# A change to a kernel

A Trainium2 kernel in raw Bass. Each change is traced through the code before it is run; then its result is given, and at the end why.

## The inputs

From the reference program:

~~~python
D_MODEL = 1024
BATCH = 1
SEQ = 512
DEPTH = 2
N_MIXERS = 4
NORM_EPS = 1e-6
NEG_INF = -1e30
D_FF = 2816
RET_HEADS = 4
RET_DK = D_MODEL // RET_HEADS
RET_DV = 2 * RET_DK
RET_CHUNK = 128
ROPE_BASE = 10000.0
NSA_HEADS = 16
NSA_GROUPS = 4
NSA_HPG = NSA_HEADS // NSA_GROUPS
NSA_DH = D_MODEL // NSA_HEADS
NSA_CMP_LEN = 32
NSA_CMP_STRIDE = 16
NSA_CMP_HID = 4 * NSA_DH
NSA_SEL_LEN = 64
NSA_N_SEL = 16
NSA_WINDOW = 512
NSA_Q_BLOCK = 32
NSA_FORCE_BONUS = 1e4
SSD_D_INNER = 2 * D_MODEL
SSD_HEADDIM = 64
SSD_HEADS = SSD_D_INNER // SSD_HEADDIM
SSD_GROUPS = 4
SSD_HPG = SSD_HEADS // SSD_GROUPS
SSD_STATE = 128
SSD_CONV = 4
SSD_CONV_DIM = SSD_D_INNER + 2 * SSD_GROUPS * SSD_STATE
SSD_CHUNK = 256
DIL_PATTERN = ((128, 1), (512, 4), (2048, 16))
DIL_HEADS = 8
DIL_DH = D_MODEL // DIL_HEADS
DIL_Q_BLOCK = 128
kernel_name = "hybrid_interleaved_retnet_nsa_ssd_dilated"
~~~

The reference program's inputs, by name, type and shape:

~~~text
x: float32 [1, 512, 1024]
norm_ffn1: float32 [2, 1024]
ffn1_w_in: float32 [2, 1024, 5632]
ffn1_w_out: float32 [2, 2816, 1024]
norm_mix: float32 [2, 1024]
norm_ffn2: float32 [2, 1024]
ffn2_w_in: float32 [2, 1024, 5632]
ffn2_w_out: float32 [2, 2816, 1024]
norm_final: float32 [1024]
ret_w_in: float32 [1, 1024, 6144]
ret_gn_gain: float32 [1, 2048]
ret_w_out: float32 [1, 2048, 1024]
nsa_w_in: float32 [1, 1024, 2608]
nsa_cmp_pos: float32 [1, 2, 32, 64]
nsa_cmp_w1: float32 [1, 2, 2048, 256]
nsa_cmp_w2: float32 [1, 2, 256, 64]
nsa_w_out: float32 [1, 1024, 1024]
ssd_w_in: float32 [0, 1024, 5152]
ssd_conv_w: float32 [0, 4, 3072]
ssd_conv_b: float32 [0, 3072]
ssd_dt_bias: float32 [0, 32]
ssd_a_log: float32 [0, 32]
ssd_d: float32 [0, 32]
ssd_norm: float32 [0, 2048]
ssd_w_out: float32 [0, 2048, 1024]
dil_w_in: float32 [0, 1024, 9216]
dil_w_out: float32 [0, 1024, 1024]
~~~

## The kernel

This version passes the check below. Parts that the changes do not touch are left out, as marked.

~~~python
from contextlib import ExitStack
import numpy as np
import concourse.bass as bass
import concourse.mybir as mybir
F32 = mybir.dt.float32
F32R = mybir.dt.float32r
BF16 = mybir.dt.bfloat16
ACT = mybir.ActivationFunctionType
ALU = mybir.AluOpType
AX_X = mybir.AxisListType.X
ds = bass.ds
P = 128
SEQ = 512
# ... lines 14 to 16 left out
TOK_TILES = SEQ // P
D_TILES = D_MODEL // P
UNIT = 2048
PAIR = 2 * P
FF_PAIRS = D_FF // PAIR
RET_HEADS = 4
RET_DK = D_MODEL // RET_HEADS
RET_DV = 2 * RET_DK
RET_E_TILES = RET_DV // P
RET_K0 = RET_HEADS * RET_DK
RET_V0 = 2 * RET_K0
RET_G0 = RET_V0 + RET_HEADS * RET_DV
# ... lines 29 to 35 left out
N_GATES = 3 * NSA_HEADS
# ... lines 37 to 45 left out
NEG_RAW = -1e30 / NSA_SCALE
SEL_LEN, N_SEL, WINDOW = 64, 16, 512
# ... lines 48 to 54 stand in the diff
N_PHASES = len(PHASE_USES)
FFN_NO = {0: 0, 2: 1, 3: 2, 5: 3}
RET_PHASE, NSA_PHASE = 1, 4
USES0 = [[sum(u[s] for u in PHASE_USES[:ph]) for s in range(3)] for ph in range(N_PHASES)]
OUT0 = [sum(PHASE_OUT[:ph]) for ph in range(N_PHASES + 1)]
OUT_READY0 = [n // D_TILES * (D_TILES - 1) for n in OUT0]
ROW_NORM = [0, 16, 32, 8, 24, 40, 48]
ROW_GN = 56
ROW_POS = 72
N_ROWS = ROW_POS + 2 * CMP_K_TILES
ITEMS = [(pair, ib, par) for pair in range(2) for ib in range(TOK_TILES) for par in range(2)]
N_ITEMS = len(ITEMS)
LATE_ITEMS = 4
BATCHES = [(pair, ib, pars) for pair in range(2) for ib in range(TOK_TILES)
           for pars in (((0, 1),) if ib < 2 else ((0,), (1,)))]
BATCH_OF = [next(b for b, (pair, ib, pars) in enumerate(BATCHES) if (pair, ib) == (i[0], i[1]) and i[2] in pars)
# ... lines 71 to 74 left out
MID_SQUARES = RET_HEADS * RET_E_TILES
WORK = 9472
V_WORDS = TOK_TILES * 2 * NSA_HKV
# ... lines 78 to 83 stand in the diff
    return m + (RET_HEADS if m > RET_PHASE else 0)
def sums_before(m):
    return (D_TILES - 1) * m + ((RET_E_TILES - 1) * RET_HEADS if m > RET_PHASE else 0)
def width(ib):
    return (ib + 1) * P
def build(nc, t):
# ... lines 90 to 94 left out
    with ctx:
        staged = [sb(f"staged{s}", [P, UNIT]) for s in range(3)]
        w_hi_all = sb("w_hi", [P, 3, UNIT], F32R)
        w_lo_all = sb("w_lo", [P, 3, UNIT], F32R)
        w_hi = [w_hi_all[:, s, :] for s in range(3)]
        w_lo = [w_lo_all[:, s, :] for s in range(3)]
        h = sb("h", [P, D_TILES, SEQ])
        u_hi = sb("u_hi", [P, D_TILES, SEQ], F32R)
        u_lo = sb("u_lo", [P, D_TILES, SEQ], F32R)
# ... lines 104 to 120 left out
        cols = sb("cols", [P, N_ROWS])
# ... lines 122 to 150 left out
        decay = area("ret", RET_HEADS * SEQ)
# ... lines 152 to 198 left out
        bank = [banks2[b // 2][:, b % 2, :] for b in range(8)]
        loaded = [sem(f"loaded{s}") for s in range(3)]
        split_hi = [sem(f"split_hi{s}") for s in range(3)]
        split_lo = [sem(f"split_lo{s}") for s in range(3)]
        unit_used = [sem(f"unit_used{s}") for s in range(3)]
# ... lines 204 to 216 left out
        h_added = sem("h_added")
# ... lines 218 to 225 left out
        u_ready = sem("u_ready")
# ... lines 227 to 250 left out
        out_scaled = sem("out_scaled")
# ... lines 252 to 263 left out
        ckv_ready = sem("ckv_ready")
# ... lines 265 to 274 left out
        v_all_ready = sem("v_all_ready")
# ... lines 276 to 314 left out
        def _(sp):
            def load(slot, use, pieces):
                if not isinstance(use, int) or use > 0:
                    sp.wait_ge(split_lo[slot], use)
                for dst, src in pieces:
                    sp.dma_start(dst, src).then_inc(loaded[slot], 16)
# ... lines 321 to 338 left out
            def load_nsa(g, s):
# ... lines 340 to 343 left out
                load(2, s[2] + g, [(out_view(staged[2][:]), nsa_w_out[:, ds(g * 2, 2), :])])
# ... lines 345 to 357 left out
            load(0, 0, [(in_view(staged[0][:]), ffn_w_in[0][:, :, 0:PAIR])])
            load(1, 0, [(in_view(staged[1][:]), ffn_w_in[0][:, :, D_FF:D_FF + PAIR])])
# ... lines 360 to 366 left out
            with sp.Fori(1, FF_PAIRS) as j:
# ... lines 368 to 370 left out
            sp.dma_start(decay, t["c_decay"]).then_inc(ret_loaded, 16)
            with sp.Fori(0, RET_HEADS) as hd:
                load_ret(hd)
            with sp.Fori(0, FF_PAIRS) as j:
                load_ffn(2, j)
            with sp.Fori(0, FF_PAIRS) as j:
                load_ffn(3, j)
            s = USES0[NSA_PHASE]
            for c in range(2):
                load(c, s[c], [(in_view(staged[c][:]),
                                nsa_w_in[:, :, NSA_KV0 + c * NSA_HKV:NSA_KV0 + (c + 1) * NSA_HKV])])
            load(2, s[2], [(staged[2][:, 0:D_TILES * N_GATES].rearrange("p (k c) -> p k c", k=D_TILES),
# ... lines 383 to 389 stand in the diff
                load_nsa(g, [n + first for n, first in zip(s, NSA_FIRST)])
            load_ffn(5, 0, KEY_PIECES)
            with sp.Fori(1, FF_PAIRS) as j:
                load_ffn(5, j)
            for n in range(2 * TOK_TILES):
                half, a = n // TOK_TILES, n % TOK_TILES
                sp.wait_ge(y_copied[a % 2], 2 * half + a // 2 + 1)
                sp.dma_start(t["out"][0, a * P:(a + 1) * P, half * SEQ:(half + 1) * SEQ],
                             x_tok[:, a, half * SEQ:(half + 1) * SEQ]).then_inc(stored, 16)
            sp.wait_ge(stored, 16 * 2 * TOK_TILES)
        def loaded_value(slot, use, group=None):
            if slot == 1 and group is not None:
                return (USES0[NSA_PHASE][1] + NSA_FIRST[1]) * 16 + (group + 1) * (16 * KEY_PIECES)
            return use * 16 + 16
        def item_scores(n):
            pair, ib, par = ITEMS[n]
            at = par * width(ib) if len(BATCHES[BATCH_OF[n]][2]) == 2 else 0
            return banks2[BATCH_OF[n] % 2][:, :, at:at + width(ib)]
        @block.tensor
        def _(pe):
            def products(out, l_hi, l_lo, r_hi, r_lo, first, last):
                pe.matmul(out, l_hi, r_hi, start=first, stop=False)
                pe.matmul(out, l_hi, r_lo, start=False, stop=False)
                return pe.matmul(out, l_lo, r_hi, start=False, stop=last)
            def project_pair(slot, banks, ready, need_u=None, between=None):
                hi, lo = in_view(w_hi[slot]), in_view(w_lo[slot])
                for i, b in enumerate(banks):
                    for k in range(D_TILES):
                        if need_u is not None and i == 0:
                            pe.wait_ge(u_ready, need_u + k + 1)
                        m = products(b, hi[:, k, i * P:(i + 1) * P], lo[:, k, i * P:(i + 1) * P],
                                     u_hi[:, k, :], u_lo[:, k, :], k == 0, k == D_TILES - 1)
# ... lines 422 to 425 left out
                m.then_inc(unit_used[slot], 1)
# ... lines 427 to 441 left out
            def ffn_a(ph, j, need_u=None):
                pe.wait_ge(split_lo[0], USES0[ph][0] + j + 1)
# ... lines 444 to 446 left out
            def ffn_b(ph, j, between=None):
                pe.wait_ge(split_lo[1], USES0[ph][1] + j + 1)
# ... lines 449 to 451 left out
            def out_tiles(tiles, ks):
                hi, lo = out_view(w_hi[2]), out_view(w_lo[2])
                for d, b in tiles:
# ... lines 455 to 457 left out
                    if ks[-1] == 1:
                        m.then_inc(out_ready if d < D_TILES - 1 else unit_used[2], 1)
            def ffn_out(ph, i, last=False):
                f = 2 * FF_PAIRS * FFN_NO[ph]
                before = OUT0[ph] + D_TILES + i * D_TILES
                pe.wait_ge(split_lo[2], USES0[ph][2] + i + 1)
# ... lines 464 to 484 left out
            def retention_head(hd, first=False):
                s = USES0[RET_PHASE]
                pe.wait_ge(split_lo[0], s[0] + hd * 3 + 1)
                if not first:
                    pe.wait_ge(out_scaled, hd * 8 - 2)
                project_pair(0, bank[0:2], qk_ready, need_u=D_TILES * RET_PHASE if first else None)
                pe.wait_ge(split_lo[1], s[1] + hd * 3 + 1)
                if first:
                    norm_sums(RET_PHASE)
                else:
                    pe.wait_ge(out_scaled, hd * 8)
                project_pair(1, bank[2:4], qk_ready, between=(lambda: norm_spread(RET_PHASE)) if first else None)
                if first:
                    pe.wait_ge(rstd_copied, RET_PHASE + 1)
                for n, slot, use in ((0, 2, s[2] + hd * 2), (1, 0, s[0] + hd * 3 + 1)):
                    hi, lo = v_view(w_hi[slot]), v_view(w_lo[slot])
                    pe.wait_ge(split_lo[slot], use + 1)
# ... lines 502 to 508 left out
                    m.then_inc(unit_used[slot], 1)
# ... lines 510 to 516 left out
                for n, slot, use in ((0, 1, s[1] + hd * 3 + 1), (1, 2, s[2] + hd * 2 + 1)):
                    pe.wait_ge(split_lo[slot], use + 1)
# ... lines 519 to 528 left out
                def out(n, tiles):
                    hi, lo = out_view(w_hi[n]), out_view(w_lo[n])
                    for d in tiles:
# ... lines 532 to 535 left out
                        if d == D_TILES - 1:
                            m.then_inc(unit_used[n], 1)
                        elif n == 1:
                            m.then_inc(out_ready, 1)
                pe.wait_ge(split_lo[0], s[0] + hd * 3 + 3)
# ... lines 541 to 546 left out
                pe.wait_ge(split_lo[1], s[1] + hd * 3 + 3)
# ... lines 548 to 553 left out
            def compression():
                s = USES0[NSA_PHASE]
                pe.wait_ge(split_lo[0], s[0] + 1)
                project_pair(0, bank[0:2], ct_ready, need_u=D_TILES * NSA_PHASE)
                norm_sums(NSA_PHASE)
                hi = w_hi[2][:, 0:D_TILES * N_GATES].rearrange("p (k c) -> p k c", k=D_TILES)
                lo = w_lo[2][:, 0:D_TILES * N_GATES].rearrange("p (k c) -> p k c", k=D_TILES)
                pe.wait_ge(split_lo[2], s[2] + 1)
                for k in range(D_TILES):
                    m = products(bank[7][0:N_GATES, :], hi[:, k, :], lo[:, k, :], u_hi[:, k, :], u_lo[:, k, :],
                                 k == 0, k == D_TILES - 1)
                m.then_inc(unit_used[2], 1)
                def after_first():
                    norm_spread(NSA_PHASE)
                    pe.wait_ge(gates_copied, 1)
                    for a in range(TOK_TILES):
                        m = pe.transpose(bank[7][:, a * N_GATES:(a + 1) * N_GATES],
                                         gates_fm[0:N_GATES, a * P:(a + 1) * P], ident[0:N_GATES, 0:N_GATES])
# ... lines 572 to 595 stand in the diff
                    pe.wait_ge(cx_split, 2 * c + half + 1)
                    pe.wait_ge(split_lo[slot], s[slot] + use + 1)
                    for k in range(D_TILES):
                        kk = half * D_TILES + k
                        m = products(bank[4 + c][0:N_WIN, 0:CMP_HID], c_xhi[:, kk, :], c_xlo[:, kk, :], hi[:, k, :],
                                     lo[:, k, :], kk == 0, kk == CMP_K_TILES - 1)
                    m.then_inc(unit_used[slot], 1)
                def turn_hidden(c):
                    pe.wait_ge(chid_silu, c + 1)
                    if c == 1:
                        pe.wait_ge(chid_copied, 1)
                    for m2 in range(2):
# ... lines 608 to 619 stand in the diff
                    m = pe.matmul(bank[7][:, 0:N_WIN], c_w2[:, 0, m2, :], c_hid[:, m2, :], start=m2 == 0, stop=m2 == 1)
                m.then_inc(ckv_ready, 1)
# ... lines 622 to 629 left out
                m.then_inc(ckv_ready, 1)
            def nsa_group(g):
                s = USES0[NSA_PHASE]
                before = OUT0[NSA_PHASE] + D_TILES + g * D_TILES
                hi, lo = key_view(w_hi[1]), key_view(w_lo[1])
                pe.wait_ge(split_lo[1], s[1] + g + (NSA_FIRST[1] + 1))
                pe.wait_ge(v_all_set, TOK_TILES)
                pe.wait_ge(h_added, before - 3)
                for k in range(D_TILES):
                    m = products(bank[0], hi[:, k, :], lo[:, k, :], u_hi[:, k, :], u_lo[:, k, :],
                                 k == 0, k == D_TILES - 1)
                m.then_inc(unit_used[1], 1)
                pe.wait_ge(split_lo[0], s[0] + g + (NSA_FIRST[0] + 1))
# ... lines 643 to 647 left out
                for n in range(8):
# ... lines 649 to 651 left out
                    m = products(bank[4][:, n * 2 * CMP_PAD:(n + 1) * 2 * CMP_PAD].rearrange("p (a n) -> p a n", a=2),
# ... lines 653 to 655 left out
                def scores(b):
# ... lines 657 to 659 left out
                    elif b > 1:
                        last = batch_end(BATCH_OF.index(b - 2))
                        pe.wait_ge(s_exp, g * (2 * N_ITEMS) + 2 * (last + 1))
# ... lines 663 to 671 left out
                def turn(n):
                    pair, ib, par = ITEMS[n]
                    for br in range(2):
                        pe.wait_ge(p_ready, g * (2 * N_ITEMS) + (2 * n + br + 1))
                        if n >= 1:
                            pe.wait_ge(pt_copied[br], g * N_ITEMS + n)
# ... lines 678 to 681 left out
                def values(n):
                    pair, ib, par = ITEMS[n]
                    o = bank[6 + pair][par * NSA_DH:(par + 1) * NSA_DH, ib * P:(ib + 1) * P]
                    for br in range(2):
                        pe.wait_ge(pt_copied[br], g * N_ITEMS + (n + 1))
# ... lines 687 to 701 left out
                for n in range(N_ITEMS + 1):
                    if n < N_ITEMS and n == batch_end(n) and BATCH_OF[n] + 2 < len(BATCHES):
                        scores(BATCH_OF[n] + 2)
# ... lines 705 to 713 left out
                    if n == N_ITEMS // 2 + 1:
# ... lines 715 to 721 left out
                    if n < N_ITEMS:
                        turn(n)
                pe.wait_ge(split_lo[2], s[2] + g + (NSA_FIRST[2] + 1))
# ... lines 725 to 734 left out
            for a in range(TOK_TILES):
                pe.wait_ge(x_loaded[a], 16)
                for d in range(D_TILES):
                    if a == 0 and d == D_TILES - 1:
                        pe.wait_ge(cols_ready, 1)
                    m = pe.transpose(bank[d][:, a * P:(a + 1) * P], x_tok[:, a, d * P:(d + 1) * P], ident[:])
                    if a == TOK_TILES - 1:
# ... lines 742 to 749 stand in the diff
            with pe.Fori(0, NSA_GROUPS) as g:
                nsa_group(g)
# ... lines 752 to 767 left out
        def _(act):
            def split(slot, use, value=None):
                act.wait_ge(loaded[slot], loaded_value(slot, use) if value is None else value)
                if not isinstance(use, int) or use > 0:
                    act.wait_ge(unit_used[slot], use)
                act.activation(w_hi[slot], staged[slot][:], ACT.Copy).then_inc(split_hi[slot], 1)
# ... lines 774 to 782 left out
            def norm_copy(m):
                copy_rstd(norms_before(m), bank[5], rstd_b)
            def norm(m):
                last = m == N_PHASES
                for d in range(D_TILES):
                    gain = cols[:, ROW_NORM[m] + d:ROW_NORM[m] + d + 1]
                    act.wait_ge(h_added, OUT0[m] + d + 1)
                    if d == 0:
                        act.wait_ge(cols_ready, 1)
                    act.activation(y[:, d, :] if last else u_hi[:, d, :], h[:, d, :], ACT.Copy, scale=gain)\
                       .then_inc(y_ready if last else u_hi_ready, 1)
                    if d >= 3:
                        act.wait_ge(sq_summed, sums_before(m) + d - 2)
                    act.activation(sq_sum[:] if d == 0 else sq[:, d % 2, :], h[:, d, :], ACT.Square)\
                       .then_inc(squared, 1)
            def ffn_pair(ph, j, more=True, first=False):
                s, no = USES0[ph], FF_PAIRS * FFN_NO[ph]
                later = ph == N_PHASES - 1
                if first:
                    norm_root(ph)
                    split(0, s[0] + j + 1)
                    norm_copy(ph)
                for i in range(2):
                    act.wait_ge(a_scaled, 2 * no + 1 + i + j * 2)
                    if ph > 0 or not first:
                        act.wait_ge(silu_r_ready, 2 * no - 1 + i + j * 2)
                    act.activation(silu_a[:, i, :], a_scaled_t[:, i, :], ACT.Silu).then_inc(silu_ready, 1)
                if more and not first:
# ... lines 811 to 815 left out
                if more:
                    split(1, s[1] + j + 1, value=(s[1] + 2) * 16 + j * 16 + 16 * (KEY_PIECES - 1) * (NSA_GROUPS + 1) if later else None)
            def ffn(ph):
                ffn_pair(ph, 0, first=True)
                last = ph == N_PHASES - 1
                with act.Fori(1, FF_PAIRS - (1 if last else 0)) as j:
# ... lines 822 to 828 stand in the diff
                        act.wait_ge(rotated, hd * 4 + (2 * n + i + 1))
                        act.activation(r_hi[n][:, i, :], r_g[:, 2 * i, :], ACT.Copy).then_inc(rot_hi, 1)
                split(2, s[2] + hd * 2)
                if first:
                    norm_root(RET_PHASE)
                split(0, s[0] + hd * 3 + 1)
                if first:
                    norm_copy(RET_PHASE)
                rotated_hi(0)
                split(1, s[1] + hd * 3 + 1)
                rotated_hi(1)
                split(2, s[2] + hd * 2 + 1)
                for a in range(TOK_TILES):
                    if a < TOK_TILES - 1:
                        act.wait_ge(v_ready, hd * 3 + a + 1)
                    else:
                        act.wait_ge(unit_used[0], s[0] + hd * 3 + 2)
                    if first and a == 0:
                        act.wait_ge(rstd_ready, RET_PHASE + 1)
                    act.activation(r_v[:, a, :], bank[4 + a], ACT.Copy, scale=rstd[:, a:a + 1]).then_inc(v_copied, 1)
                split(0, s[0] + hd * 3 + 2)
                for e in range(RET_E_TILES):
                    act.wait_ge(g_scaled, hd * 4 + e + 1)
                    act.activation(r_g[:, e, :], r_g[:, e, :], ACT.Silu).then_inc(silu_g_ready, 1)
                    if e == 1:
                        split(1, s[1] + hd * 3 + 2)
                for e in range(RET_E_TILES + 1):
                    if e < RET_E_TILES:
                        act.wait_ge(o_ready, hd * 4 + e + 1)
                        if e == 3:
                            act.wait_ge(sq_summed, 2 * (D_TILES - 1) + 1 + hd * 3)
                        act.activation(sq_sum[:] if e == 0 else sq[:, e % 2, :], bank[e], ACT.Square)\
                           .then_inc(squared, 1)
                    if e >= 1:
                        act.wait_ge(gated, hd * 4 + e)
                        act.activation(mid_hi[:, e - 1, :], r_g[:, e - 1, :], ACT.Copy).then_inc(z_hi_ready, 1)
# ... lines 865 to 870 stand in the diff
                def windows_hi(c, half):
# ... lines 872 to 891 stand in the diff
                    act.activation(gates[:, a, :], bank[7][:, a * N_GATES:(a + 1) * N_GATES], ACT.Sigmoid,
                                   scale=rstd[:, a:a + 1]).then_inc(gates_set, 1)
# ... lines 894 to 919 stand in the diff
                act.wait_ge(gk_scaled, g + 1)
                act.wait_ge(halves_zeroed, 5)
# ... lines 922 to 925 left out
                split(1, s[1] + g + (NSA_FIRST[1] + 1), value=loaded_value(1, None, group=g + 1))
# ... lines 927 to 932 left out
                def turned(n):
                    pair, ib, par = ITEMS[n]
                    act.wait_ge(pt_ready, g * (2 * N_ITEMS) + (2 * n + 1))
                    if n >= 2:
                        act.wait_ge(pv_done, g * N_ITEMS + (n - 1))
                    act.activation(n_pt[:, n % 2, 0, 0:width(ib)], bank[4][:, 0:width(ib)], ACT.Copy)\
                       .then_inc(pt_copied[0], 1)
                def exponents(n):
                    pair, ib, par = ITEMS[n]
                    act.wait_ge(s_biased, g * len(BATCHES) + (BATCH_OF[n] + 1))
                    if n >= 3:
                        act.wait_ge(pt_ready, g * (2 * N_ITEMS) + 2 * (n - 2))
                    for br in range(2):
                        c = slice(n % 4 * 2 + br, n % 4 * 2 + br + 1)
                        act.activation(n_p[:, n % 3, br, 0:width(ib)], item_scores(n)[:, br, :], ACT.Exp,
                                       bias=s_bias[:, c], scale=NSA_SCALE, accum_out=s_den[:, c]).then_inc(s_exp, 1)
                def o_hi(i):
                    act.wait_ge(pv_done, g * N_ITEMS + (i + 1) * (N_ITEMS // 2))
# ... lines 951 to 953 left out
                for n in range(N_ITEMS):
                    if n + 2 < N_ITEMS:
# ... lines 956 to 960 left out
                    if n == 1:
                        split(0, s[0] + g + (NSA_FIRST[0] + 1))
                    if n == N_ITEMS // 2 + 2:
# ... lines 964 to 967 left out
            norm(0)
# ... lines 969 to 977 stand in the diff
            norm(4)
            compression()
            with act.Fori(0, NSA_GROUPS) as g:
                nsa_group(g)
            norm(5)
            ffn(5)
            norm(6)
            root(norms_before(N_PHASES), bank[7], std, D_MODEL)
            act.wait_ge(rstd_ready, norms_before(N_PHASES) + 1)
            for half in range(2):
                for a in range(0, TOK_TILES, 2):
                    act.wait_ge(y_turned, half * TOK_TILES + a + 1)
                    act.activation(x_tok[:, a, half * SEQ:(half + 1) * SEQ], bank[4 * half + a], ACT.Copy,
                                   scale=rstd[:, a:a + 1]).then_inc(y_copied[0], 1)
        @block.vector
        def _(dve):
            def split(slot, use, words=UNIT):
                dve.wait_ge(split_hi[slot], use + 1)
                dve.tensor_tensor(w_lo[slot], staged[slot][:], w_hi[slot].bitcast(F32), ALU.subtract)\
                   .then_inc(split_lo[slot], 1)
# ... lines 998 to 1000 left out
            def low(m, d):
                dve.wait_ge(u_hi_ready, D_TILES * m + d + 1)
                dve.scalar_tensor_tensor(out=u_lo[:, d, :], in0=h[:, d, :],
                                         scalar=cols[:, ROW_NORM[m] + d:ROW_NORM[m] + d + 1],
                                         in1=u_hi[:, d, :].bitcast(F32), op0=ALU.mult, op1=ALU.subtract)\
                   .then_inc(u_ready, 1)
            def add_out(ph, group, bank_of, slot, use, scale, final=False):
                for d in range(D_TILES):
                    if d < D_TILES - 1:
                        dve.wait_ge(out_ready, OUT_READY0[ph] + d + 1 + group * (D_TILES - 1))
                    else:
                        dve.wait_ge(unit_used[slot], use + 1)
                    dve.wait_ge(h_added, OUT0[ph] + d + 1 + group * D_TILES)
# ... lines 1014 to 1019 left out
            def ffn_pair(ph, j, more=True, first=False):
                s, no = USES0[ph], FF_PAIRS * FFN_NO[ph]
                if first:
# ... lines 1023 to 1025 left out
                for i in range(2):
                    if i == 0:
                        dve.wait_ge(a_ready, no + j + 1)
                    else:
                        dve.wait_ge(unit_used[0], s[0] + j + 1)
                    if ph > 0 or not first:
                        dve.wait_ge(silu_ready, 2 * no - 1 + i + j * 2)
                    dve.tensor_tensor(a_scaled_t[:, i, :], bank[i], rstd_b[:], ALU.mult).then_inc(a_scaled, 1)
                if not first:
# ... lines 1035 to 1038 left out
                if ph > 0 or not first:
                    dve.wait_ge(mid_ready, 2 * no + j * 2)
                for i in range(2):
# ... lines 1042 to 1044 left out
                    else:
                        dve.wait_ge(unit_used[1], s[1] + j + 1)
# ... lines 1047 to 1052 left out
            def ffn_out(ph, i, final=False):
                add_out(ph, i, lambda d: 4 + d % 4, 2, USES0[ph][2] + i, 0.5, final)
            def ffn(ph):
                ffn_pair(ph, 0, first=True)
                last = ph == N_PHASES - 1
                with dve.Fori(1, FF_PAIRS - (1 if last else 0)) as j:
                    ffn_pair(ph, j)
# ... lines 1060 to 1066 stand in the diff
                    dve.wait_ge(qk_ready, hd * 2 + n + 1)
                    dve.wait_ge(unit_used[n], s[n] + hd * 3 + 1)
                    dve.wait_ge(tables_scaled, 2)
                    if n == 0:
                        if not first:
# ... lines 1072 to 1084 left out
                if first:
                    invert(norms_before(RET_PHASE), std, rstd)
# ... lines 1087 to 1090 left out
                split(2, s[2] + hd * 2 + 1)
                for jb in range(TOK_TILES):
# ... lines 1093 to 1099 stand in the diff
                    if e % 2 == 0:
                        dve.wait_ge(g_ready, hd * 2 + (e // 2 + 1))
                    elif e == 1:
                        dve.wait_ge(unit_used[1], s[1] + hd * 3 + 2)
                    else:
                        dve.wait_ge(unit_used[2], s[2] + hd * 2 + 2)
# ... lines 1106 to 1108 left out
                for e in range(RET_E_TILES + 1):
                    if e < RET_E_TILES:
                        gain = ROW_GN + e
# ... lines 1112 to 1118 stand in the diff
                        dve.tensor_tensor(mid_lo[:, e - 1, :], r_g[:, e - 1, :], mid_hi[:, e - 1, :].bitcast(F32),
                                          ALU.subtract).then_inc(z_ready, 1)
                invert(hd + 2, std_g, rstd_g)
                def scaled(d):
                    if d < D_TILES - 1:
                        dve.wait_ge(out_ready, OUT_READY0[RET_PHASE] + d + 1 + hd * (D_TILES - 1))
                    else:
                        dve.wait_ge(unit_used[1], s[1] + hd * 3 + 3)
                    if not first or d >= 2:
                        dve.wait_ge(h_added, OUT0[RET_PHASE] + D_TILES + (d - 1) + hd * D_TILES)
                    dve.tensor_tensor(r_out[:, d % 2, :], bank[RET_OUT_BANK[d]], rstd_gb[:], ALU.mult)\
                       .then_inc(out_scaled, 1)
                dve.wait_ge(rstd_copied, hd + 3)
                scaled(0)
                for d in range(D_TILES):
                    if d + 1 < D_TILES:
                        scaled(d + 1)
                    if d == 2:
                        split(0, s[0] + hd * 3 + 3)
# ... lines 1138 to 1143 stand in the diff
                def windows(c):
                    if c == 1:
                        dve.wait_ge(cx_added, CMP_K_TILES)
                    for g in range(NSA_GROUPS):
                        if g == 0:
                            dve.wait_ge(ct_ready, c + 1)
                        elif g == 2:
                            dve.wait_ge(unit_used[c], s[c] + 1)
# ... lines 1152 to 1159 left out
                    for kk in range(CMP_K_TILES):
                        col = ROW_POS + c * CMP_K_TILES + kk
                        dve.tensor_scalar(c_x[:, kk, :].rearrange("p (g n) -> p g n", g=NSA_GROUPS),
                                          c_t[:, :, 2 * kk:2 * kk + CMP_STRIDE * (N_CMP - 1) + 1:CMP_STRIDE],
                                          cols[:, col:col + 1], None, ALU.add).then_inc(cx_added, 1)
                def windows_lo(c, half):
                    rows = slice(half * D_TILES, (half + 1) * D_TILES)
                    dve.wait_ge(cx_hi, 2 * c + half + 1)
                    dve.wait_ge(cx_added, CMP_K_TILES * c + D_TILES * (half + 1))
                    dve.tensor_tensor(c_xlo[:, rows, :], c_x[:, rows, :], c_xhi[:, rows, :].bitcast(F32), ALU.subtract)\
                       .then_inc(cx_split, 1)
                def hidden_copied(c):
                    dve.wait_ge(chid_turned, c + 1)
                    if c == 1:
                        dve.wait_ge(ckv_ready, 1)
                    dve.tensor_copy(c_hid[:], bank[6][:, 0:2 * N_WIN].rearrange("p (a n) -> p a n", a=2))\
                       .then_inc(chid_copied, 1)
                split(2, s[2])
                invert(norms_before(NSA_PHASE), std, rstd)
                split(0, s[0] + 1)
                split(2, s[2] + 1)
                dve.wait_ge(rstd_copied, norms_before(NSA_PHASE) + 1)
                windows(0)
                windows_lo(0, 0)
# ... lines 1184 to 1196 stand in the diff
                                  c_khi[:, :, 0:N_CMP].bitcast(F32), ALU.subtract).then_inc(ckv_copied, 1)
                hidden_copied(1)
                dve.wait_ge(ckv_ready, 2)
# ... lines 1200 to 1206 stand in the diff
                dve.wait_ge(const_derived, 3)
                dve.wait_ge(ckv_copied, 2)
                dve.wait_ge(gates_set, 4)
                for of, to in ((c_khi, c_kghi), (c_klo, c_kglo)):
                    for par in range(2):
                        r = slice(par * NSA_DH, (par + 1) * NSA_DH)
                        dve.tensor_copy(to[r, par, :], of[r, ds(g, 1), :].rearrange("p a n -> p (a n)"))\
                           .then_inc(group_set, 1)
                for ib in range(TOK_TILES):
                    dve.tensor_copy(c_vg[ib * CMP_PAD:(ib + 1) * CMP_PAD, ib, :],
                                    c_v[:, ds(g, 1), :].rearrange("p a n -> p (a n)")).then_inc(group_set, 1)
                dve.wait_ge(v_all_set, TOK_TILES)
                dve.tensor_copy(n_v.rearrange("p a b d -> p (a b) d"),
                                v_all[:, :, :, ds(g * NSA_DH, NSA_DH)].rearrange("p a b d -> p (a b) d"))\
                   .then_inc(group_set, 1)
                for br in range(3):
                    dve.tensor_copy(gate_g[:, br, :].rearrange("p (b a i) -> p b a i", b=2, a=2),
                                    gates[:, :, ds(g * NSA_HPG + br * NSA_HEADS, NSA_HPG)]
                                    .rearrange("p i (a b) -> p b a i", b=2)).then_inc(group_set, 1)
                dve.wait_ge(unit_used[1], s[1] + g + (NSA_FIRST[1] + 1))
                dve.tensor_tensor(n_kf32, bank[0], rstd_b[:], ALU.mult).then_inc(gk_scaled, 1)
                split(2, s[2] + g + NSA_FIRST[2])
                dve.wait_ge(gk_hi, g * 4 + 4)
                for n in range(2):
                    r = slice(n * NSA_DH, (n + 1) * NSA_DH)
# ... lines 1232 to 1234 left out
                for n in range(2):
                    r, other = slice(n * NSA_DH, (n + 1) * NSA_DH), slice((1 - n) * NSA_DH, (2 - n) * NSA_DH)
                    dve.tensor_copy(n_klo[other, n, 1 - n, :], n_klo[r, n, n, :]).then_inc(gk_split, 1)
                for i in range(2):
                    if i == 0:
                        dve.wait_ge(gq_ready, g + 1)
                    else:
                        dve.wait_ge(unit_used[0], s[0] + g + (NSA_FIRST[0] + 1))
# ... lines 1243 to 1265 left out
                def largest(b):
                    pair, ib, pars = BATCHES[b]
                    n = BATCH_OF.index(b)
                    c = slice(n % 4 * 2, (n % 4 + len(pars)) * 2)
                    dve.wait_ge(s_ready, g * (2 * N_ITEMS) + 2 * (batch_end(n) + 1))
                    dve.reduce_max(s_max[:, c].rearrange("p (a b) -> p a b", b=2),
                                   banks2[b % 2][:, :, 0:len(pars) * width(ib)]
                                   .rearrange("p b (a n) -> p a b n", a=len(pars)), AX_X).then_inc(s_maxed, 1)
                    dve.wait_ge(s_maxed, g * len(BATCHES) + (b + 1))
                    dve.tensor_scalar(s_bias[:, c], s_max[:, c], -NSA_SCALE, None, ALU.mult).then_inc(s_biased, 1)
                def weigh(n):
# ... lines 1277 to 1279 left out
                    dve.wait_ge(s_exp, g * (2 * N_ITEMS) + 2 * (n + 1))
                    dve.reciprocal(s_rden[:, c:c + 2], s_den[:, c:c + 2]).then_inc(s_recip, 1)
                    dve.wait_ge(s_recip, g * N_ITEMS + (n + 1))
# ... lines 1283 to 1286 left out
                def turned(n):
                    pair, ib, par = ITEMS[n]
                    dve.wait_ge(pt_ready, g * (2 * N_ITEMS) + 2 * (n + 1))
                    if n >= 2:
                        dve.wait_ge(pv_done, g * N_ITEMS + (n - 1))
# ... lines 1292 to 1309 left out
                    dve.wait_ge(cs_steps, steps + 11)
                    dve.tensor_tensor(c_p, c_p, over_keys(c_fac), ALU.mult).then_inc(cs_steps, 1)
# ... lines 1312 to 1321 stand in the diff
                    if n == 2:
                        split(0, s[0] + g + (NSA_FIRST[0] + 1))
                    if n == N_ITEMS // 2 + 3:
                        o_lo(0)
                o_lo(1)
                add_out(NSA_PHASE, g, lambda d: d % 4, 2, s[2] + g + NSA_FIRST[2], 1.0)
            dve.wait_ge(rows_turned, 1)
            dve.tensor_copy(cols[:], bank[7][:, 0:N_ROWS]).then_inc(cols_ready, 1)
            dve.wait_ge(cols_ready, 1)
            for d in range(D_TILES):
# ... lines 1332 to 1335 left out
                else:
                    low(0, d - 1)
            low(0, D_TILES - 1)
            split(1, 0)
            dve.wait_ge(const_loaded, 16 * 6)
            dve.tensor_copy(ident_bf[:], ident[:]).then_inc(const_derived, 1)
            dve.tensor_copy(causal_neg_bf[:], causal_neg[:]).then_inc(const_derived, 1)
# ... lines 1343 to 1352 stand in the diff
            with dve.Fori(0, NSA_GROUPS) as g:
                nsa_group(g)
            for d in range(D_TILES):
                low(5, d)
# ... lines 1357 to 1359 left out
            for half in range(2):
                for a in range(1, TOK_TILES, 2):
                    dve.wait_ge(y_turned, half * TOK_TILES + a + 1)
                    dve.tensor_scalar(x_tok[:, a, half * SEQ:(half + 1) * SEQ], bank[4 * half + a], rstd[:, a:a + 1],
                                      None, ALU.mult).then_inc(y_copied[1], 1)
        @block.gpsimd
        def _(pool):
# ... lines 1367 to 1372 left out
            def norm(m):
                sum_tiles(squares_before(m), sums_before(m), D_TILES)
            def ffn_pair(ph, j):
                no = FF_PAIRS * FFN_NO[ph]
                for i in range(2):
                    pool.wait_ge(silu_ready, 2 * no + 1 + i + j * 2)
                    if ph > 0 or not isinstance(j, int):
                        pool.wait_ge(hid_ready, 2 * no - 1 + i + j * 2)
                    pool.tensor_tensor(silu_r[:, i, :], silu_a[:, i, :], rstd_b[:], ALU.mult).then_inc(silu_r_ready, 1)
            def ffn(ph):
                norm(ph)
                pool.wait_ge(rstd_copied, norms_before(ph) + 1)
                ffn_pair(ph, 0)
                with pool.Fori(1, FF_PAIRS) as j:
# ... lines 1387 to 1393 left out
            norm(RET_PHASE)
            pool.wait_ge(ret_loaded, 48)
            pool.wait_ge(rstd_copied, norms_before(RET_PHASE) + 1)
            pool.tensor_tensor(cos_t, cos_t, rstd_b[:], ALU.mult).then_inc(tables_scaled, 1)
            pool.tensor_tensor(sin_t, sin_t, rstd_b[:], ALU.mult).then_inc(tables_scaled, 1)
            with pool.Fori(0, RET_HEADS) as hd:
                sum_tiles(2 * D_TILES + hd * RET_E_TILES, 2 * (D_TILES - 1) + hd * (RET_E_TILES - 1), RET_E_TILES)
# ... lines 1401 to 1407 stand in the diff
            ffn(5)
            norm(N_PHASES)
# ... lines 1410 to 1412 left out
def shape_constants():
    half = RET_DK // 2
    inv = np.float32(10000.0) ** (-np.arange(half, dtype=np.float32) / np.float32(half))
    ang = inv.astype(np.float32)[:, None] * np.arange(SEQ, dtype=np.float32)[None, :]
    log_gamma = np.log1p(-np.exp2(-5.0 - np.arange(RET_HEADS, dtype=np.float64)))
    rel = np.arange(SEQ)[None, :] - np.arange(P)[:, None]
    decay = np.where(rel >= 0, np.exp(np.maximum(rel, 0) * log_gamma[:, None, None]), 0.0) * RET_DK ** -0.5
# ... lines 1420 to 1423 left out
    return {
# ... lines 1425 to 1427 left out
        "c_decay": np.ascontiguousarray(decay.transpose(1, 0, 2).reshape(P, RET_HEADS * SEQ), dtype=np.float32),
# ... lines 1429 to 1443 left out
~~~

## The check

Each version is built for the chip and then run in the instruction-level simulator with its race detector on. The run must end, and the outputs must be finite and agree with the reference within bounds. A version can fail by a data race, a semaphore race, a deadlock, NaN or inf, wrong values, a read of memory that it has not written, or a refusal by the build. The simulator fills memory that was never written with NaN and refuses most reads of bytes that still belong to an earlier tile.

## Change 1, to the kernel above

~~~diff
--- before.py
+++ after.py
@@ -48,7 +48,7 @@
 assert SEQ // SEL_LEN <= N_SEL and SEQ <= WINDOW
 FFN_USES = (FF_PAIRS,) * 3
 RET_USES = (3 * RET_HEADS, 3 * RET_HEADS, 2 * RET_HEADS)
-NSA_FIRST = (4, 3, 2)
+NSA_FIRST = (3, 4, 2)
 NSA_USES = tuple(n + NSA_GROUPS for n in NSA_FIRST)
 PHASE_USES = [FFN_USES, RET_USES, FFN_USES, FFN_USES, NSA_USES, FFN_USES]
 PHASE_OUT = [D_TILES * n for n in (FF_PAIRS, RET_HEADS, FF_PAIRS, FF_PAIRS, NSA_GROUPS, FF_PAIRS)]
@@ -78,6 +78,8 @@
 PARTS = 8320
 def batch_end(n):
     return max(i for i in range(N_ITEMS) if BATCH_OF[i] == BATCH_OF[n])
+def part(start, n):
+    return slice(start, start + n) if isinstance(start, int) else ds(start, n)
 def squares_before(m):
     return D_TILES * m + (MID_SQUARES if m > RET_PHASE else 0)
 def norms_before(m):
@@ -383,7 +385,7 @@
                             nsa_w_in[:, :, NSA_GATE0:NSA_GATE0 + N_GATES])])
             for n, slot in enumerate((0, 2)):
                 load(slot, s[slot] + 1, [(in_view(staged[slot][:]), nsa_w_in[:, :, NSA_KV0 + (3 + 2 * n) * NSA_HKV:NSA_KV0 + (4 + 2 * n) * NSA_HKV])])
-            for slot, use, c, half in ((1, 1, 0, 0), (0, 2, 0, 1), (1, 2, 1, 0), (0, 3, 1, 1)):
+            for slot, use, c, half in ((1, 1, 0, 0), (0, 2, 1, 1), (1, 2, 0, 1), (1, 3, 1, 0)):
                 load(slot, s[slot] + use, [(in_view(staged[slot][:]),
                                             tiled(t["nsa_cmp_w1"][0, c])[:, D_TILES * half:D_TILES * (half + 1), :])])
             with sp.Fori(0, NSA_GROUPS) as g:
@@ -572,24 +574,25 @@
                     m.then_inc(gates_turned, 1)
                 pe.wait_ge(split_lo[1], s[1] + 1)
                 project_pair(1, bank[2:4], ct_ready, between=after_first)
-                hi, lo = ([v[:, 0:3:2, k * PAIR:(k + 1) * PAIR] for k in range(D_TILES)] for v in (w_hi_all, w_lo_all))
-                pe.wait_ge(split_lo[0], s[0] + 2)
-                pe.wait_ge(split_lo[2], s[2] + 2)
-                for a in range(TOK_TILES):
+                hi_2, lo_2 = ([v[:, 0:3:2, k * PAIR:(k + 1) * PAIR] for k in range(D_TILES)] for v in (w_hi_all, w_lo_all))
+                def all_values(a):
+                    if a == 0:
+                        pe.wait_ge(split_lo[0], s[0] + 2)
+                        pe.wait_ge(split_lo[2], s[2] + 2)
                     if a % 2 == 0:
                         pe.wait_ge(ct_copied, 8 * (a // 2 + 1))
                     out = bank[a].rearrange("p (b c) -> p b c", b=2)
                     tokens = slice(a * P, (a + 1) * P)
                     for k in range(D_TILES - 1):
-                        products(out, u_hi[:, k, tokens], u_lo[:, k, tokens], hi[k], lo[k], k == 0, False)
+                        products(out, u_hi[:, k, tokens], u_lo[:, k, tokens], hi_2[k], lo_2[k], k == 0, False)
                     k = D_TILES - 1
-                    pe.matmul(out, u_hi[:, k, tokens], hi[k], start=False, stop=False)
-                    pe.matmul(out, u_hi[:, k, tokens], lo[k], start=False, stop=False)
+                    pe.matmul(out, u_hi[:, k, tokens], hi_2[k], start=False, stop=False)
+                    pe.matmul(out, u_hi[:, k, tokens], lo_2[k], start=False, stop=False)
                     if a < TOK_TILES - 1:
-                        pe.matmul(out, u_lo[:, k, tokens], hi[k], start=False, stop=True).then_inc(v_all_ready, 1)
+                        pe.matmul(out, u_lo[:, k, tokens], hi_2[k], start=False, stop=True).then_inc(v_all_ready, 1)
                     else:
                         for b, slot in ((1, 2), (0, 0)):
-                            pe.matmul(out[:, b, :], u_lo[:, k, tokens], hi[k][:, b, :], start=False, stop=b == 0)\
+                            pe.matmul(out[:, b, :], u_lo[:, k, tokens], hi_2[k][:, b, :], start=False, stop=b == 0)\
                               .then_inc(unit_used[slot], 1)
                 def hidden(c, half, slot, use):
                     hi, lo = in_view(w_hi[slot]), in_view(w_lo[slot])
@@ -608,12 +611,16 @@
                         m = pe.transpose(bank[6][:, m2 * N_WIN:(m2 + 1) * N_WIN],
                                          c_hid_tok[0:N_WIN, m2 * P:(m2 + 1) * P], ident[0:N_WIN, 0:N_WIN])
                     m.then_inc(chid_turned, 1)
+                all_values(0)
+                all_values(1)
                 pe.wait_ge(rstd_copied, norms_before(NSA_PHASE) + 1)
                 hidden(0, 0, 1, 1)
-                hidden(0, 1, 0, 2)
-                hidden(1, 0, 1, 2)
+                all_values(2)
+                hidden(0, 1, 1, 2)
+                all_values(3)
+                hidden(1, 0, 1, 3)
                 turn_hidden(0)
-                hidden(1, 1, 0, 3)
+                hidden(1, 1, 0, 2)
                 pe.wait_ge(gates_set, 4)
                 pe.wait_ge(chid_copied, 1)
                 for m2 in range(2):
@@ -742,8 +749,9 @@
                         m.then_inc(x_turned, 1)
             ffn(0)
             retention_head(0, first=True)
-            with pe.Fori(1, RET_HEADS) as hd:
+            with pe.Fori(1, RET_HEADS - 1) as hd:
                 retention_head(hd)
+            retention_head(RET_HEADS - 1)
             ffn(2)
             ffn(3)
             compression()
@@ -822,7 +830,7 @@
                     ffn_pair(ph, j)
                 if last:
                     ffn_pair(ph, FF_PAIRS - 1, more=False)
-            def retention_head(hd, first=False):
+            def retention_head(hd, first=False, last=False):
                 s = USES0[RET_PHASE]
                 def rotated_hi(n):
                     for i in range(2):
@@ -865,6 +873,8 @@
                 root(hd + 2, bank[3], std_g, RET_DV)
                 copy_rstd(hd + 2, bank[3], rstd_gb)
                 split(0, s[0] + hd * 3 + 3)
+                if last:
+                    norm(RET_PHASE + 1)
                 split(1, s[1] + hd * 3 + 3)
             def compression():
                 s = USES0[NSA_PHASE]
@@ -872,20 +882,20 @@
                     rows = slice(half * D_TILES, (half + 1) * D_TILES)
                     act.wait_ge(cx_added, CMP_K_TILES * c + D_TILES * (half + 1))
                     if c == 1:
-                        act.wait_ge(unit_used[1 - half], s[1 - half] + 2 + half)
+                        act.wait_ge(unit_used[1], s[1] + 2 + half)
                     act.activation(c_xhi[:, rows, :], c_x[:, rows, :], ACT.Copy).then_inc(cx_hi, 1)
                 def silu_hidden(c):
-                    act.wait_ge(unit_used[0], s[0] + 3 + c)
+                    act.wait_ge(unit_used[1 - c], s[1 - c] + 3)
                     if c == 1:
                         act.wait_ge(chid_turned, 1)
                     act.activation(c_hid_tok[0:N_WIN, :], bank[4 + c][0:N_WIN, 0:CMP_HID], ACT.Silu).then_inc(chid_silu, 1)
                 split(2, s[2])
                 norm_root(NSA_PHASE)
                 split(0, s[0] + 1)
-                norm_copy(NSA_PHASE)
                 act.wait_ge(unit_used[2], s[2] + 1)
                 act.activation(gates_fm[0:N_GATES, :], bank[7][0:N_GATES, :], ACT.Copy).then_inc(gates_copied, 1)
                 split(2, s[2] + 1)
+                norm_copy(NSA_PHASE)
                 act.wait_ge(gates_turned, 1)
                 act.wait_ge(rstd_ready, norms_before(NSA_PHASE) + 1)
                 for a in range(TOK_TILES):
@@ -894,26 +904,30 @@
                 windows_hi(0, 0)
                 windows_hi(0, 1)
                 split(1, s[1] + 1)
-                for a in range(TOK_TILES):
+                def copy_values(a):
                     if a < TOK_TILES - 1:
                         act.wait_ge(v_all_ready, a + 1)
                     else:
                         act.wait_ge(unit_used[0], s[0] + 2)
                     act.activation(v_all[:, a, :, :], bank[a].rearrange("p (b c) -> p b c", b=2), ACT.Copy,
                                    scale=rstd[:, a:a + 1]).then_inc(v_all_set, 1)
+                copy_values(0)
+                copy_values(1)
+                split(1, s[1] + 2)
+                windows_hi(1, 0)
+                copy_values(2)
+                split(1, s[1] + 3)
+                windows_hi(1, 1)
+                silu_hidden(0)
+                copy_values(3)
                 split(0, s[0] + 2)
-                windows_hi(1, 0)
-                split(1, s[1] + 2)
-                silu_hidden(0)
-                windows_hi(1, 1)
-                split(0, s[0] + 3)
-                split(1, s[1] + 3, value=loaded_value(1, None, group=0))
+                split(1, s[1] + 4, value=loaded_value(1, None, group=0))
                 act.wait_ge(const_set, 5)
                 act.wait_ge(ckv_ready, 1)
                 act.activation(c_khi[:, :, 0:N_CMP], bank[7][:, 0:N_WIN].rearrange("p (g n) -> p g n", g=NSA_GROUPS),
                                ACT.Copy).then_inc(ck_hi, 1)
                 silu_hidden(1)
-                split(0, s[0] + 4)
+                split(0, s[0] + 3)
             def nsa_group(g):
                 s = USES0[NSA_PHASE]
                 split(2, s[2] + g + NSA_FIRST[2])
@@ -969,9 +983,9 @@
             ffn(0)
             norm(1)
             retention_head(0, first=True)
-            with act.Fori(1, RET_HEADS) as hd:
+            with act.Fori(1, RET_HEADS - 1) as hd:
                 retention_head(hd)
-            norm(2)
+            retention_head(RET_HEADS - 1, last=True)
             ffn(2)
             norm(3)
             ffn(3)
@@ -1060,7 +1074,7 @@
                 if last:
                     ffn_pair(ph, FF_PAIRS - 1, more=False)
                 ffn_out(ph, FF_PAIRS - 1, final=not last)
-            def retention_head(hd, first=False):
+            def retention_head(hd, first=False, last=False):
                 s = USES0[RET_PHASE]
                 def rotate(n, x):
                     prods = ((0, x[0], cos_t), (1, x[1], sin_t), (2, x[0], sin_t), (3, x[1], cos_t))
@@ -1093,7 +1107,7 @@
                     n = SEQ - jb * P
                     dve.wait_ge(scores_ready, hd * 4 + jb + 1)
                     dve.tensor_tensor(r_p[:, r_p_at[jb]:r_p_at[jb] + n], bank[jb][:, 0:n],
-                                      decay[:, 0:n] if first else decay[:, ds(hd * SEQ, n)],
+                                      decay[:, part(hd * SEQ, n)],
                                       ALU.mult).then_inc(decayed, 1)
                 split(0, s[0] + hd * 3 + 2)
                 for e in range(RET_E_TILES):
@@ -1112,7 +1126,7 @@
                         dve.wait_ge(silu_g_ready, hd * 4 + e + 1)
                         dve.wait_ge(squared, 2 * D_TILES + e + 1 + hd * RET_E_TILES)
                         dve.scalar_tensor_tensor(out=r_g[:, e, :], in0=bank[e],
-                                                 scalar=cols[:, gain:gain + 1] if first else cols[:, ds(hd * 4 + gain, 1)],
+                                                 scalar=cols[:, part(hd * 4 + gain, 1)],
                                                  in1=r_g[:, e, :], op0=ALU.mult, op1=ALU.mult).then_inc(gated, 1)
                     if e >= 1:
                         dve.wait_ge(z_hi_ready, hd * 4 + e)
@@ -1138,6 +1152,10 @@
                     dve.wait_ge(out_scaled, d + 1 + hd * D_TILES)
                     dve.wait_ge(h_added, OUT0[RET_PHASE] + d + 1 + hd * D_TILES)
                     dve.tensor_tensor(h[:, d, :], h[:, d, :], r_out[:, d % 2, :], ALU.add).then_inc(h_added, 1)
+                    if last and d >= 1:
+                        low(RET_PHASE + 1, d - 1)
+                if last:
+                    low(RET_PHASE + 1, D_TILES - 1)
                 split(1, s[1] + hd * 3 + 3)
             def compression():
                 s = USES0[NSA_PHASE]
@@ -1184,13 +1202,13 @@
                 windows_lo(0, 1)
                 split(1, s[1] + 1)
                 windows(1)
+                split(1, s[1] + 2)
+                windows_lo(1, 0)
+                split(1, s[1] + 3)
+                windows_lo(1, 1)
+                hidden_copied(0)
                 split(0, s[0] + 2)
-                windows_lo(1, 0)
-                split(1, s[1] + 2)
-                hidden_copied(0)
-                windows_lo(1, 1)
-                split(0, s[0] + 3)
-                split(1, s[1] + 3)
+                split(1, s[1] + 4)
                 dve.wait_ge(const_set, 5)
                 dve.wait_ge(ck_hi, 1)
                 dve.tensor_tensor(c_klo[:, :, 0:N_CMP], bank[7][:, 0:N_WIN].rearrange("p (g n) -> p g n", g=NSA_GROUPS),
@@ -1200,7 +1218,7 @@
                 dve.tensor_copy(c_v[0:N_CMP, :, :],
                                 bank[7][0:N_CMP, 0:NSA_GROUPS * NSA_DH].rearrange("p (g d) -> p g d", g=NSA_GROUPS))\
                    .then_inc(ckv_copied, 1)
-                split(0, s[0] + 4)
+                split(0, s[0] + 3)
             def nsa_group(g):
                 s = USES0[NSA_PHASE]
                 dve.wait_ge(halves_zeroed, 5)
@@ -1312,10 +1330,10 @@
                 largest(0)
                 weigh(0)
                 for n in range(N_ITEMS):
+                    if n + 2 < N_ITEMS and BATCH_OF[n + 2] > BATCH_OF[n + 1]:
+                        largest(BATCH_OF[n + 2])
                     if n + 1 < N_ITEMS:
                         weigh(n + 1)
-                    if n + 2 < N_ITEMS and BATCH_OF[n + 2] > BATCH_OF[n + 1]:
-                        largest(BATCH_OF[n + 2])
                     if n == 0:
                         compressed_weights()
                     turned(n)
@@ -1343,10 +1361,9 @@
             dve.tensor_scalar(cmp_neg[:], cmp_mask[:], -1.0, -NEG_RAW, ALU.add, ALU.mult).then_inc(const_derived, 1)
             ffn(0)
             retention_head(0, first=True)
-            with dve.Fori(1, RET_HEADS) as hd:
+            with dve.Fori(1, RET_HEADS - 1) as hd:
                 retention_head(hd)
-            for d in range(D_TILES):
-                low(2, d)
+            retention_head(RET_HEADS - 1, last=True)
             ffn(2)
             ffn(3)
             compression()
@@ -1401,7 +1418,7 @@
             ffn(2)
             ffn(3)
             norm(NSA_PHASE)
-            pool.wait_ge(ckv_ready, 2)
+            pool.wait_ge(unit_used[0], USES0[NSA_PHASE][0] + 3)
             for zeroed in (n_khi, n_klo, c_kghi, c_kglo):
                 pool.memset(zeroed.bitcast(F32), 0.0).then_inc(halves_zeroed, 1)
             pool.memset(c_vg, 0.0).then_inc(halves_zeroed, 1)
~~~

### Trace

1. The hunks, in order:
- `NSA_FIRST` becomes (3, 4, 2); this feeds the slot uses and `USES0[5]`.
- `part` is new: a slice or `ds`.
- The SP load order changes for the four compression weight halves.
- PE: `all_values(a)` becomes a function (banks 0 to 3, names `hi_2`/`lo_2`), interleaved with `hidden` (banks 4, 5). `hidden` calls take new slots and uses.
- PE, ACT and DVE: retention head 3 leaves the loop. On ACT, `norm(2)` moves inside it; on DVE, `low(2, d)` does.
- ACT compression: new `unit_used` waits, later `norm_copy`, interleaved `copy_values`, new splits.
- DVE: `part` on `decay` and `cols`, new split order, `largest` ahead of `weigh`.
- Pool: the memsets wait on `unit_used[0]` instead of `ckv_ready`.

2. Slot accounting. Do the uses agree on every queue? Take s as the phase bases. Slot 0: use 0 projection, use 1 values, use 2 `hidden(1, 1, 0, 2)`. Slot 1: use 0 projection, use 1 (0,0), use 2 (0,1), use 3 (1,0). Slot 2: gates, values. The SP tuples `(1,1,0,0), (0,2,1,1), (1,2,0,1), (1,3,1,0)` name (slot, use, c, half) and match the PE calls one by one. Totals before the groups are 3, 4, 2, equal to `NSA_FIRST`. Group 0's key wait on `split_lo[1]` is s1+5, met by `split(1, s[1] + 4)`; its query wait is s0+4, met by `split(0, s[0] + 3)`. `loaded_value(1, None, group=0)` gives (s1+4)*16 plus one group of pieces, which counts the four earlier single loads. Phase uses become 7, 8, 6; the last group's split of slot 0 is s0+7, the next phase's use 0. This closes.

3. PE order in compression: `all_values(0)`, `all_values(1)`, hidden(0,0), values 2, hidden(0,1), values 3, hidden(1,0), turn 0, hidden(1,1). `unit_used[1]` reaches s1+1 (projection), +2, +3, +4. `unit_used[0]` reaches +1, +2 at values 3, +3 at hidden(1,1).
Does an open accumulation lose its written bits? Bank 4 is open between the hidden halves while value tiles start bank 2. The Trainium skill's PSUM page says a starting matmul clears only its own 2 KiB bank in the quadrants it writes, so bank 4 keeps its sum. The local `hi, lo` inside `hidden` cannot disturb `hi_2, lo_2`.

4. Is `c_xhi` overwritten while still read? ACT `windows_hi(1, 0)` waits `unit_used[1] >= s1+2`, the end of hidden(0,0), which reads rows 0 to 7. `windows_hi(1, 1)` waits s1+3, the end of hidden(0,1). `windows_lo(1, half)` waits `cx_hi` 3 and 4, so `c_xlo` inherits the order. `silu_hidden(0)` waits s1+3, bank 4 complete; `silu_hidden(1)` waits s0+3, bank 5 complete. All close.

5. Is there a cycle in compression? ACT: windows_hi(0,*), split(1,+1), copies 0 and 1, split(1,+2), windows_hi(1,0), copy 2, split(1,+3), windows_hi(1,1), silu 0, copy 3, split(0,+2), split(1,+4).
DVE: windows(0), both lows, split(1,+1), windows(1), split(1,+2), low(1,0), split(1,+3), low(1,1), hidden_copied(0), split(0,+2), split(1,+4).
- PE hidden(0,0) needs `split_lo[1]` s1+2, from DVE split(1,+1).
- ACT split(1,+2) needs `unit_used[1]` s1+2; PE has no further dependence before it.
- PE values 2 need `ct_copied` 16, expected from windows(1) (its increment is in left-out lines), which precedes DVE split(1,+2).
- PE hidden(0,1) needs DVE split(1,+2), whose high half ACT has given.
- ACT split(1,+3) needs hidden(0,1). PE values 3 follow without ACT.
- PE hidden(1,0) needs DVE split(1,+3) and `cx_split` 3; both are ahead of hidden_copied(0).
- PE turn 0 needs silu 0, which is ahead of copy 3.
- PE hidden(1,1) needs split(0,+2), whose ACT part waits `unit_used[0]` s0+2 from values 3.
SP waits `split_lo[0] >= s0+2` for its second tuple, given early. Group 0's loads wait splits s0+3, s1+4 and s2+2, all of which precede ACT's split(1,+4). No cycle.

6. `norm_copy` after the gate copy. PE `norm_spread` writes what `norm_copy` reads in bank 5, and the next bank 5 writer is hidden(1,0), after PE's `rstd_copied` wait. PE's spread does not need `gates_copied`; the gate copy needs only `unit_used[2]`. ACT split(2,+1) needs the SP load, released by DVE split(2, s2), which precedes DVE's `rstd_copied` wait. Closed.

7. Retention peel. With hd = 3 as an int, `part(1536, n)` is a slice in the 2048-word decay, and `part(12 + gain, 1)` reaches columns 68 to 71, below `ROW_POS` 72. With hd = 0 it is the old slice. PE, ACT and DVE run heads 0, 1-2, 3; SP and Pool still run four. PE's last-head waits hold as numbers: `out_scaled` 22 and 24.

8. `norm(2)` inside head 3. `h_added` after tile d is OUT0[1]+8+24+d+1 = OUT0[2]+d+1, exactly the wait. Are `u_hi` and `u_lo` still being read? The tile-0 addition follows out products, which PE performs after all projections of head 3, and matmuls complete in program order. DVE at d adds tile d, then `low(2, d-1)` needs ACT tile d-1, which needs `h_added` for d-1, already issued. ACT at d >= 3 waits for Pool sums, and Pool's norm does not wait for DVE in any printed line. DVE's split(0) at d = 2 needs the ACT split placed before `norm`. ACT split(1) comes after `norm`, and DVE's counterpart after all lows. The `sq_sum` reuse follows `root(hd + 2)`, which reads the sums' result. Closed.

9. `largest` before `weigh`. `BATCH_OF` is 0,0,1,1,2,3,4,5,6,6,7,7,8,9,10,11. At n = 0, `largest(1)` uses scores issued in PE's opening. At n = 3, `largest(3)` needs PE iteration 3, which needs turn(2), hence weigh(2), done, and `pt_copied` of item 1, done. Its `s_exp` wait for item 3 needs exponents(3), whose bias came from `largest(1)`. At n = 4, the scores come from PE iteration 4 and need weigh(3) and item 4's exponents, whose bias came at n = 2. At n = 11, batch 9 needs PE iteration 11 and weigh(10), done. At n = 13, batch 11 needs item 13's exponents, which weigh(13) already awaited.
Ring of four: `largest` for items n+2 and n+3 writes slots (n+2)%4 and (n-1)%4; weigh(n) has already awaited the exponents of n-1. weigh(n+1) uses a different slot. The `n_p` ring is guarded by `pt_ready`. No hazard.

10. Pool memset. The old wait `ckv_ready >= 2` followed every compression matmul; the new one passes after hidden(1,1), while `c_hid_tok`, `c_hid` and `c_w2` are still in use, and `c_khi`, `c_klo` and `c_v` may be unwritten. Could `n_khi`, `n_klo`, `c_kghi`, `c_kglo` or `c_vg` share words with them? The area layout is left out and cannot be settled. If they overlay only `c_x`, `c_xhi`, `c_xlo` or `c_t`, the order holds: those reads feed hidden(1,1) through `cx_hi` and `cx_split`, and that matmul completes last. The count s0+3 has one meaning, since further `unit_used[0]` increments come only after hidden(1,1), in the groups and in `ffn(5)`.

11. Weighing. No printed line gives a fault. The riskiest new access is the early Pool memset, closed by `unit_used[0]` s0+3 for the window buffers and open only through the unseen layout; next is the `c_xhi` overwrite, closed by `unit_used[1], s[1] + 2 + half`. The forecast is a pass, with a data race in the memset as the residual risk.

Verdict before the run: it passes the check (chance of passing: 82 in 100).

### Result

The version failed with a data race.

~~~text
PsumBankConflict: PSUM bank conflict (core 0): DVE READ(banks0) and the earlier PE WRITE(banks0) both use PSUM bank 0, partitions 0-31, and nothing orders them: the earlier instruction is PE instruction #3362 and engine DVE is only synchronized with PE instructions through #3343.
Prior Instruction I-2177 :  PE Matmult wait:S[u_ready]>=17 out=[dt.float32@banks0_set:[[1024, 128], [1, 512]]] in=[dt.float32r@u_hi_set:[[4096, 128], [1, 512]], dt.float32r@w_hi_set:[[6144, 128], [1, 128]]] start_tensor_calc=True stop_tensor_calc=False tile_size=(128, 128) tile_position=(0, 0) 
Current Instruction I-6244 : DVE TensorTensor wait:S[h_added]>=123 out=[dt.float32@work_set+7168:[[9472, 128], [1, 512]]] in=[dt.float32@banks0_set:[[1024, 128], [1, 512]], dt.float32@rstd_gb_set:[[512, 128], [1, 512]]] op=AluOpType.mult  update:S[out_scaled]++1
~~~

## Trying a fix

The DVE read is `scaled(4)` of head 3: 123 is `OUT0[RET_PHASE]` 88 + 8 + 3 + 24. The earlier PE write waits `u_ready` 17, so it is the k = 0 projection of `ffn(2)` into bank 0. Before the change every `low(2, d)` followed the whole head, so `u_ready` 17 implied that all out tiles were read. Now `low(RET_PHASE + 1, d - 1)` runs at d = 1, while `scaled(4)` runs at d = 3. PE can overwrite tile 4 first. PE must wait for the bank's last read. The loop heads do this with `hd * 8 - 2` before `bank[0:2]`; for a fifth head that is 30. A wait on PE keeps the early `low`. The k = 7 wait, `u_ready` 24, follows every `scaled` and so covers the later banks.

~~~diff
--- before.py
+++ after.py
@@ -753,4 +753,5 @@
                 retention_head(hd)
             retention_head(RET_HEADS - 1)
+            pe.wait_ge(out_scaled, RET_HEADS * D_TILES - 2)
             ffn(2)
             ffn(3)
~~~

Count 30 arrives with `scaled(5)`, after the read of bank 0. DVE reaches it through `low` of tiles 0 to 2, which need ACT and earlier additions but no `ffn(2)` matmul, so no cycle forms. Counts 31 and 32 follow on the same queue, so the semaphore is safe. The failure may have hidden a later fault: the early Pool memset over an unseen layout, or the reordered compression. That is the main weight against a pass. Chance of passing: 77 in 100.

The patched version passed the check.

The run confirms the wait on `out_scaled` (simulator only, not run on a chip). It cures the fault and keeps the early lows and the peeled head. For bank 0 the count 29 would do; 30 also holds the first projection of `ffn(2)` behind `scaled(5)`. `RET_OUT_BANK` stands in left-out lines, so that `scaled(4)` is the last read of bank 0 is inferred from the message and from the loop heads' `hd * 8 - 2`. The feared Pool memset and the compression order passed in the same run, but no run tested either alone. No other printed place needs the same wait.

## Why change 1 failed

A wait on a compute instruction's increment orders the compute work that comes before that increment on its producer's queue, and what that work waited for. It does not order work that the producer issues later. `u_ready` protected these reads of PSUM only because the kernel before the change ran `low(2, d)` after the whole head. The PE's other printed wait before that matmul, `pe.wait_ge(split_lo[0], ...)` in `ffn_a`, is met by the DVE's split at `d == 2`, too early to help.

A chip is harmed too: output tile 4 can be replaced before it is read, and the Trainium skill's PSUM page says that a TensorE write and a VectorE read of one bank and quadrant at once raise `PSUM_COLLISION`, with wrong data (not run).

The trace in hindsight. Step 8 went wrong. It tested moving `low(2, d)` only against readers of `u_hi` and `u_lo`, the sums and deadlock, then wrote "Closed." It never asked what else `u_ready` had been ordering.

Step 7 came near: it listed `out_scaled` 22 and 24 as holding for head 3. Those protect head 3's own projections against head 2's reads. No printed wait did the same job for the projection after head 3.

Step 11 wrote "No printed line gives a fault", which is false: the diff puts `low(RET_PHASE + 1, 0)` before `scaled(4)`, and the loop heads' `out_scaled` wait before `bank[0:2]` shows that late tiles have to be read first. It put the residual risk in the Pool memset. The patched version keeps that memset and passed. The counts in steps 2, 5 and 9 hold.

To carry over. When the increment of a semaphore is moved earlier on its engine, list all the storage, here the PSUM banks, that the waiting engine writes or reads after that wait, and check that each access which used to come before the increment is still ordered where the two conflict. Where a wait guards storage against the next trip of a loop and the code after the loop overwrites the same storage, something must order that write too, such as a wait of its own, or another wait that already implies it.
